# A change to a kernel

A Trainium2 kernel in raw Bass. Each change is traced through the code before it is run; then its result is given, and at the end why.

## The inputs

From the reference program:

~~~python
D_MODEL = 1024
BATCH = 1
SEQ = 128
DEPTH = 2
DEC_BATCH = 1
DEC_SEQ = 256
PAST_LEN = 128
GRID_W = 64
N_MIX = (DEPTH + 1) // 2
N_CONV = DEPTH // 2
MLA_HEADS = 8
MLA_NOPE = 64
MLA_ROPE = 32
MLA_V = 64
Q_LORA = 384
KV_LORA = 256
ROPE_BASE = 10000.0
Q_BLOCK = 128
RET_HEADS = 8
RET_DK = 64
RET_DV = 64
RET_CHUNK = 128
EVEN_SPLITS = (Q_LORA, KV_LORA, MLA_ROPE, RET_HEADS * RET_DK, RET_HEADS * RET_DK,
               RET_HEADS * RET_DV, RET_HEADS * RET_DV)
IN_EVEN = sum(EVEN_SPLITS)
MIX_WIDTH = MLA_HEADS * MLA_V + RET_HEADS * RET_DV
CONV_W = 3
D_FF = 2816
N_EXPERTS = 8
TOP_K = 2
D_FF_EXPERT = 2816
ALPHA = (2.0 * DEPTH) ** 0.25
BETA = (8.0 * DEPTH) ** -0.25
kernel_name = 'hybrid_mla_retention_shortconv_diffusion_step'
~~~

The reference program's inputs, by name, type and shape:

~~~text
x_prompt: float32 [1, 128, 1024]
x_sample: float32 [1, 256, 1024]
c: float32 [1, 1024]
cache_ckv: float32 [1, 1, 128, 256]
cache_kpe: float32 [1, 1, 128, 32]
state_ret_fwd: float32 [1, 1, 8, 64, 64]
state_ret_bwd: float32 [1, 1, 8, 64, 64]
c_ctx: float32 [1024]
w_mod: float32 [2, 1024, 6144]
b_mod: float32 [2, 6144]
ln_g: float32 [2, 2, 1024]
ln_b: float32 [2, 2, 1024]
w_in_mix: float32 [1, 1024, 2720]
q_a_gain: float32 [1, 384]
kv_a_gain: float32 [1, 256]
w_q_b: float32 [1, 384, 768]
w_kv_b: float32 [1, 256, 1024]
ret_decay_fwd: float32 [1, 8]
ret_decay_bwd: float32 [1, 8]
w_out_mix: float32 [1, 1024, 1024]
w_in_conv: float32 [1, 1024, 3072]
conv_w: float32 [1, 3, 1024]
w_out_conv: float32 [1, 1024, 1024]
ffn_gate: float32 [1, 1024, 2816]
ffn_up: float32 [1, 1024, 2816]
ffn_down: float32 [1, 2816, 1024]
router_w: float32 [1, 1024, 8]
router_b: float32 [1, 8]
exp_gate: float32 [1, 8, 1024, 2816]
exp_up: float32 [1, 8, 1024, 2816]
exp_down: float32 [1, 8, 2816, 1024]
~~~

## The kernel

This version passes the check below. Parts that the changes do not touch are left out, as marked.

~~~python
from contextlib import ExitStack
import numpy as np
import concourse.bass as bass
from concourse import mybir
from concourse.bass import ds
F32 = mybir.dt.float32
F32R = mybir.dt.float32r
I32 = mybir.dt.int32
ALU = mybir.AluOpType
ACT = mybir.ActivationFunctionType
AX = mybir.AxisListType.X
P = 128
D = 1024
KD = D // P
TILES = 3
T_ALL = TILES * P
PAST = 128
Q_LORA, KV_LORA, ROPE, NOPE, HEADS, DV = 384, 256, 32, 64, 8, 64
HD = HEADS * DV
KQ, KKV = Q_LORA // P, KV_LORA // P
IN_EVEN = Q_LORA + KV_LORA + ROPE + 4 * HD
FF = 2816
N_EXP = 8
# ... lines 24 to 28 left out
C_Q, C_KV, C_PE = 0, Q_LORA, Q_LORA + KV_LORA
C_RQ = C_PE + ROPE
C_RK, C_RV, C_RG = C_RQ + HD, C_RQ + 2 * HD, C_RQ + 3 * HD
PROJ_CHUNKS = [(0, C_RQ // 2), (C_RQ // 2, C_RQ // 2), (C_RQ, 512), (C_RK, 512), (C_RV, 512), (C_RG, 512)]
RET_CHUNKS = range(2, 6)
UNIT = 2048
RAW = 3
SPLIT = 3
AHEAD = 2
PAIR = 256
PAIRS = FF // PAIR
PHASE_PAIRS = [range(0, 6), range(6, PAIRS)]
PHASE_DOWN = [[2] * len(p) for p in PHASE_PAIRS]
WIDE = 2 * PAIR
CHUNK_PAIRS = [(0, 1), (2, 3), (4, 5), (6, 7), (8, 9), (10,)]
# ... lines 44 to 50 stand in the diff
MOD_IN_PROJ = [6, 7]
MOD_AFTER_PROJ = [8, 9]
# ... lines 53 to 61 left out
GATES = (4, 5, 10, 11, 16, 17)
MOD_POSTS = [sum(2 if MOD_CHUNKS[g][1] % 3 == 2 else 1 for g in MOD_ORDER[:i]) for i in range(len(MOD_ORDER) + 1)]
GATE_PLACE = [MOD_ORDER.index(g) for g in (4, 10, 16, 22)]
def _stream():
    out, at = [], {}
    def add(name, n, key=None):
        at[name if key is None else (name, key)] = len(out)
        out.extend((name, key, i) for i in range(n))
# ... lines 70 to 95 left out
    add("out1", 4)
    return out, at
# ... lines 98 to 104 stand in the diff
    return U_MOE + u
R_COND, R_QG, R_CONVW, R_BMOD = 0, 16, 19, 43
def _constants():
    i = np.arange(P, dtype=np.float32)
    row, col = i[:, None], i[None, :]
    parts = {}
# ... lines 111 to 140 left out
    at, cols = 0, {}
    for k, v in parts.items():
        cols[k] = (at, at + v.shape[1])
# ... lines 144 to 148 left out
def weight_unit(w, n, expert=None):
    def halves(mat, c0, width, k0, nk):
        half = (nk + 1) // 2
        src = mat.rearrange("(k p) n -> p k n", p=P)
        return [(b - a, src[:, k0 + a:k0 + b, c0:c0 + width]) for a, b in ((0, half), (half, nk))]
    def rows(mat, k0):
        src = mat.rearrange("(k p) n -> p k n", p=P)
        return [(1, src[:, k0 + a:k0 + a + 1, :]) for a in (0, 1)]
    def ffn(gate, up, down, i):
        for phase in (0, 1):
            pairs, downs = PHASE_PAIRS[phase], PHASE_DOWN[phase]
            if i < 2 * len(pairs):
                chunk = CHUNK_PAIRS[PHASE_CHUNKS[phase][i // 4]]
                c, k0 = chunk[0] * PAIR, 4 * (i % 2)
                if len(chunk) == 2:
                    return halves((gate, up)[i % 4 // 2], c, WIDE, k0, 4)
                return [(4, m.rearrange("(k p) n -> p k n", p=P)[:, k0:k0 + 4, c:c + PAIR]) for m in (gate, up)]
            i -= 2 * len(pairs)
            if i < len(downs):
# ... lines 168 to 174 stand in the diff
        return halves(w["w_mod"][layer], (2 * v + half) * 512, 512, 4 * i, 4)
    if name == "proj":
        c0, width = PROJ_CHUNKS[key[0]]
# ... lines 178 to 184 left out
    if name == "ffn":
        return ffn(w["ffn_gate"][0], w["ffn_up"][0], w["ffn_down"][0], key)
    if name == "conv":
# ... lines 188 to 194 stand in the diff
    return slice(0, first), slice(first, words)
def build(nc, t, outs):
    ctx = ExitStack()
    with ctx:
        sems = {}
        def sem(name):
            if name not in sems:
                sems[name] = ctx.enter_context(nc.semaphore(name))
            return sems[name]
        KB = 1024
        base = nc.sbuf_base
        base += (-base) % 64
        arena_bytes = nc.sbuf_usable_end - base - 256
        ctx.enter_context(nc.sbuf_tensor("arena", [P, (arena_bytes - 64) // 4], F32))
        at = [base + 64]
# ... lines 210 to 214 left out
        def place(name, shape, dtype, where, offset=0):
            return nc.alloc_sbuf_tensor_at(name, shape, dtype, offset=where + offset)
# ... lines 217 to 224 left out
        R_H, R_G, R_P, R_Y = region(24 * KB), region(24 * KB), region(36 * KB), region(12 * KB)
        R_S = region(9 * KB)
# ... lines 227 to 230 left out
        R_COND_T = region(4 * KB)
# ... lines 232 to 245 left out
        ident = cst("ident")
# ... lines 247 to 249 left out
        qnT = [place(f"qnT_{x}", [P, KQ, T_ALL], F32R, R_P, ret_cols + o * tile_bytes) for x, o in (("hi", 1), ("lo", 2))]
# ... lines 251 to 280 left out
        gT = [place(f"gT_{x}", [P, KD, T_ALL], F32R, R_G, o * KB) for x, o in (("hi", 0), ("lo", 12))]
# ... lines 282 to 285 left out
        m4_mid = [place(f"m4_mid_{x}", [P, 512], F32R, R_P, o * tile_bytes) for x, o in (("hi", 2), ("lo", 1))]
# ... lines 287 to 295 left out
        Y = place("Y", [P, TILES, D], F32, R_Y)
# ... lines 297 to 300 left out
        g_rows = place("g_rows", [P, D], F32, R_S, 4608)
# ... lines 302 to 305 left out
        y_dram = nc.dram_tensor("y_rows", [N_EXP * T_ALL, D], F32).ap()
        E = place("E", [P, 2, 3 * P], F32, R_Y, 6 * KB)
        ET = place("ET", [P, 2, 3 * P], F32, R_Y, 9 * KB)
        ckv_c = place("ckv_c", [P, KV_LORA], F32, R_S, 0)
# ... lines 310 to 317 stand in the diff
        ln_rows_late = place("ln_rows_late", [P, 2, D], F32, R_P, 27 * KB)
        posm = own("posm", [P, TILES, N_EXP + 1])
        wt = own("wt", [P, 2, TILES])
        y_at = own("y_at", [P, 2, TILES], I32)
        row_at = own("row_at", [P, 1], I32)
# ... lines 323 to 329 left out
        ps = ctx.enter_context(nc.psum_tensor("ps", [P, 8, 512], F32))
        block = ctx.enter_context(nc.Block())
        def val(k, per, e):
            return k if e is None else e * per + k
# ... lines 334 to 347 stand in the diff
            done = [0]
            def upto(n, ahead=AHEAD):
                while done[0] < min(n + ahead + 1, U_MOE + AHEAD + 1):
# ... lines 351 to 353 left out
        class Routed:
# ... lines 355 to 358 left out
                self.behind = [eng.alloc_register(f"{name}_{what}") for what in ("tiles", "parts")]
# ... lines 360 to 371 left out
            def by_tiles(self, e, expert):
# ... lines 373 to 382 left out
                with nc.body(f"{name}_more{e}", valid_engines=[self.kind]):
# ... lines 384 to 386 left out
                    with eng.Else():
                        expert(3, e, tiles0, parts0)
                        self.add(3)
                    eng.nop()
# ... lines 391 to 404 stand in the diff
        def product3(out, a, b, start, stop):
# ... lines 406 to 415 stand in the diff
            return m4_last[MOD_LAST.index(g)][:, :] if g in MOD_LAST else m4[:, :]
# ... lines 417 to 419 left out
        @block.sync
        def _(sp):
# ... lines 422 to 429 stand in the diff
                sp.dma_start(vec_rows[at:at + n, part, :], src).then_inc(sem(name), 16)
            rows(0, 8, 0, t["c_ctx"].rearrange("(r n) -> r n", n=P), "cond_in")
            rows(8, 8, 0, t["c"].rearrange("b (r n) -> (b r) n", n=P), "cond_in")
            sp.dma_start(const[:, :], t["const"]).then_inc(sem("const_in"), 16)
# ... lines 434 to 439 left out
            rows(80, 32, 1, t["ln_b"].rearrange("l s (r n) -> (l s r) n", n=P))
# ... lines 441 to 447 stand in the diff
                dst = outs[0][0] if i == 0 else outs[1][0, (i - 1) * P:i * P, :]
                sp.dma_start(dst, X[:, i, :]).then_inc(sem("y_stored"), 16)
            sp.wait_ge(sem("y_stored"), 16 * TILES)
# ... lines 451 to 456 left out
        def _(pool):
# ... lines 458 to 462 left out
            def get(dst, src, name):
                pool.dma_start(dst, src).then_inc(sem(name), 16)
            pool.wait_ge(sem("w_used"), 3)
            get(X[:, 0, :], t["x_prompt"][0], "x_in")
            get(X[:, 1:3, :], t["x_sample"][0].rearrange("(t p) d -> p t d", p=P), "x_in")
            pool.wait_ge(sem("w_used"), 2 * len(MOD_FIRST))
# ... lines 469 to 507 left out
            for k in range(4):
# ... lines 509 to 511 left out
                elif k == 3:
                    pool.wait_ge(sem("h_landed"), 16)
                    for e in range(1, N_EXP):
# ... lines 515 to 521 stand in the diff
                        pool.wait_ge(sem("by_lo"), KD)
                for j, name in enumerate(("ln_g", "ln_b")):
                    get((ln_rows, ln_rows, ln_rows_late, last_rows)[k][:, j, :], t[name][layer, sub].unsqueeze(0).broadcast_to([P, D]), "ln_rows_in")
# ... lines 525 to 538 left out
                        pool.wait_ge(sem("ln_rows_in"), 32 * (k + 1))
# ... lines 540 to 551 left out
        def _(pe):
            mm = nc.tensor.matmul
            pending = []
            def mod_products(g, halves=(0, 1)):
# ... lines 556 to 560 left out
                for half in halves:
                    w = Weights(pe, AT["mod", g] + half)
                    for k in range(4):
                        kc, cols = 4 * half + k, slice(k * 512, (k + 1) * 512)
# ... lines 565 to 895 left out
            def down(src, widths, unit, acc, tiles, first, last_phase, ready, e=None, by_tile=False, between=lambda: None):
# ... lines 897 to 918 left out
                for i in range(tiles):
                    at = k
# ... lines 921 to 947 left out
            for _ in down(mixT, [2] * 4, lambda j: U_OUT0 + j, all_banks, TILES, True, True, ready_mix, by_tile=True,
                          between=lambda: turn_x(1, (0,))):
                pass
            turn_x(1, (1,))
            def ffn(src, unit, tiles, e, before_unit=lambda u: None, before_tile=lambda u, i: None,
# ... lines 953 to 959 stand in the diff
                    pe.wait_ge(sem("prod_ready"), val(chunks0 + min(c // 2, CHUNKS - 1) + 1, per_chunk, e))
                    cols = c % 2 * PAIR
                    prev = c - 1 if tiles == 3 else c - 2
                    if e is None and c == PHASE_PAIRS[1][0]:
                        pe.wait_ge(sem("post_done"), MOD_POSTS[MOD_ORDER.index(MOD_IN_FFN[30])])
                    if pairs0 + prev >= 0 and prev >= 0:
                        pe.wait_ge(sem("pT_lo"), val(pairs0 + prev + 1, per, e))
                    for i in range(tiles):
                        b = (7 if i == 2 else 6) if tiles == 3 else 6 + c % 2
                        o = (i % 2) * PAIR
                        for j in (0, 1):
                            last = nc.tensor.transpose(ps[:, b, o + j * P:o + (j + 1) * P], prod[i][:, cols + j * P:cols + (j + 1) * P], ident)
                    last.then_inc(sem("pT_turned"), 1)
# ... lines 973 to 979 left out
                            pe.wait_ge(sem("sg_ready"), val(chunks0 + c, per_chunk, e))
# ... lines 981 to 1013 left out
                        pe.wait_ge(sem("prod_ready"), val(chunks0 + c + 1, per_chunk, e))
                    def ready(k):
                        if k % 2 == 0:
                            pe.wait_ge(sem("pT_lo"), val(pairs0 + pairs[0] + k // 2 + 1, per, e))
# ... lines 1018 to 1033 left out
                    pe.wait_ge(sem("pT_lo"), len(PHASE_PAIRS[0]) if u < 20 else PAIRS)
# ... lines 1035 to 1103 left out
            def gather(g, bank):
                pe.wait_ge(sem("sel_ready"), g + 1)
                for half in (0, 1):
                    cols = slice(half * 512, half * 512 + 512)
# ... lines 1108 to 1111 left out
                    last.then_inc(sem("g_out"), 1)
            def next_rows(g, bank):
                pe.wait_ge(sem("sel_ready"), g + 1)
                for i in range(TILES):
                    last = mm(ps[:, bank, 0:1], sel[:, i, :].bitcast(F32), cst("token")[:, i:i + 1],
                              start=i == 0, stop=i == TILES - 1)
                last.then_inc(sem("g_out"), 2)
            def turn_rows(g, bank, rows):
                for half in (0, 1):
                    pe.wait_ge(sem("g_in"), g * 2 + 2)
                    for k in range(4):
                        kc = 4 * half + k
                        last = nc.tensor.transpose(ps[:, bank + half, k * P:(k + 1) * P],
                                                   rows[:, kc * P:(kc + 1) * P], ident)
                    last.then_inc(sem("g_turned"), 1)
            gather(0, 4)
            mod_post(MOD_LAST[1], (0,))
            turn_rows(0, 4, g_rows)
            mod_post(MOD_LAST[1], (1,))
            pe.wait_ge(sem("counts_ready"), 1)
# ... lines 1132 to 1138 stand in the diff
                    if e:
                        pe.wait_ge(sem("y_staged"), tiles0)
                    for s in range(1, tiles):
                        g = tiles0 + s
                        gather(g, bank)
# ... lines 1144 to 1171 stand in the diff
        def _(act):
            split = splitter(lambda n: act_split(act, n))
# ... lines 1174 to 1178 left out
            def mod_copy(g):
                act.wait_ge(sem("w_used"), AT["mod", g] + 2)
                dst = gate_parts(g)[0] if g in GATES else mod_sums(g)
                nc.scalar.copy(dst, ps[:, 6, :]).then_inc(sem("m4_ready"), 1)
# ... lines 1183 to 1187 left out
            def modulate(norm, shift, scale, dst=None):
                for n in range(2 * TILES):
                    i, half = n // 2, n % 2
                    done = 2 * TILES * norm + n
                    cols = slice(i * P, (i + 1) * P)
# ... lines 1193 to 1225 left out
                act.wait_ge(sem("w_used"), n + 1)
# ... lines 1227 to 1263 left out
                    act.wait_ge(sem("w_used"), done + 1)
# ... lines 1265 to 1287 left out
                    act.wait_ge(sem("w_used"), AT["proj", (RET_CHUNKS[chunk], half)] + 1)
# ... lines 1289 to 1344 left out
            for i in range(TILES):
                act.wait_ge(sem("ret_out"), i + 1)
                nc.scalar.copy(mix[1][:, i, :], ps[:, 3 + i, :]).then_inc(sem("ret_in"), 1)
            def mix_hi(chunks):
                for k in chunks:
                    act.wait_ge(sem("mix_turned"), k + 1)
                    nc.scalar.copy(mixT[0][:, k, :], ps[:, 6 + k % 2, 0:T_ALL]).then_inc(sem("mixT_hi"), 1)
# ... lines 1352 to 1358 left out
            act.wait_ge(sem("folded"), 1)
            modulate(1, 2, 3)
# ... lines 1361 to 1367 stand in the diff
                    for i in range(tiles):
                        b = (7 if i == 2 else 6) if tiles == 3 else 6 + c % 2
                        o = (i % 2) * PAIR
                        last = nc.scalar.copy(prodT[0][:, k:k + 2, i * P:(i + 1) * P],
                                              ps[:, b, o:o + PAIR].rearrange("p (j n) -> p j n", j=2))
                    last.then_inc(sem("pT_hi"), 1)
                u = 0
                for phase in (0, 1):
                    waiting = []
                    for c in PHASE_CHUNKS[phase]:
                        wide = len(CHUNK_PAIRS[c]) == 2
                        for q in range(4 if wide else 2):
                            splits(u)
                            u += 1
                            if waiting:
                                hidden_hi(waiting.pop(0))
                            if q == 1:
                                act.wait_ge(sem("w_used"), val(unit(u - 1) + 1, FFN_UNITS, e))
                                n = WIDE if wide else PAIR
                                for i in range(tiles):
                                    last = nc.scalar.activation(prod[i][:, 0:n], ps[:, i, 0:n], ACT.Silu)
                                last.then_inc(sem("sg_ready"), 1)
                        waiting = list(CHUNK_PAIRS[c])
                    for d_ in range(len(PHASE_DOWN[phase])):
                        splits(u)
                        u += 1
                        if waiting:
                            hidden_hi(waiting.pop(0))
                    after_phase(phase, u)
            def dense_phase(phase, u):
                if phase == 0:
                    act.wait_ge(sem("w_used"), dense_unit(u - 1) + 1)
# ... lines 1400 to 1422 left out
                            act.wait_ge(sem("w_used"), unit + 1)
# ... lines 1424 to 1450 left out
            def rows_in(g, bank, rows):
                for half in (0, 1):
                    act.wait_ge(sem("g_out"), g * 2 + (half + 1))
                    nc.scalar.copy(rows[:, 512 * half:512 * half + 512], ps[:, bank + half, :]).then_inc(sem("g_in"), 1)
            def gathered_hi(g, bank, s):
                for half in (0, 1):
                    act.wait_ge(sem("g_turned"), g * 2 + (half + 1))
                    nc.scalar.copy(gT[0][:, 4 * half:4 * half + 4, s * P:(s + 1) * P],
                                   ps[:, bank + half, :].rearrange("p (k n) -> p k n", k=4)).then_inc(sem("g_hi"), 1)
            rows_in(0, 4, g_rows)
            gathered_hi(0, 4, 0)
            act.wait_ge(sem("h_landed"), 16)
            act.wait_ge(sem("y_filled"), 16 * N_EXP)
# ... lines 1464 to 1502 stand in the diff
        def _(dve):
            split = splitter(lambda n: dve_split(dve, n))
# ... lines 1505 to 1512 left out
            def gate_lo(g):
                if g not in low_part_done:
                    hi, lo = gate_parts(g)
                    dve.wait_ge(sem("m4_ready"), MOD_ORDER.index(g) + 1)
                    tt(lo, ps[:, 6, :], hi.bitcast(F32), ALU.subtract).then_inc(sem("m4_lo"), 1)
                    low_part_done.add(g)
            def mod_out(g, conds=(0, 1)):
                layer, v, half = MOD_CHUNKS[g]
                posts = MOD_POSTS[MOD_ORDER.index(g)]
                if v % 3 == 2:
# ... lines 1523 to 1526 left out
                    for cond in conds:
                        dve.wait_ge(sem("post_ready"), posts + cond + 1)
                        cols = slice(half * 512, half * 512 + 512)
                        bias = gate_bias_mid if g in MOD_MID else gate_bias_last if g in MOD_LAST else gate_bias
                        bank = 7 - cond if g in GATES else 7
                        tt(gate_bc[:, cond, cols], ps[:, bank, :], bias[:, cols], ALU.add).then_inc(sem("post_done"), 1)
                else:
# ... lines 1534 to 1536 left out
                    src = ps[:, 7, 0:8].rearrange("p (k c) -> p k c", c=2)
# ... lines 1538 to 1560 left out
                dve.wait_ge(sem("ln_rows_in"), 32 * (k + 1))
                tt(X[:, i, :], X[:, i, :], rows[:, 0, :], ALU.mult).then_inc(sem("x_scaled"), 1)
                dve.wait_ge(sem("x_scaled"), TILES * k + i + 1)
                tt(X[:, i, :], X[:, i, :], rows[:, 1, :], ALU.add).then_inc(sem("x_full"), 1)
# ... lines 1565 to 1578 left out
                        dve.wait_ge(sem("x_full"), TILES * (k - 1) + i + 1)
# ... lines 1580 to 1589 left out
                        dve.wait_ge(sem("ln_rows_in"), 32 * (k + 1))
# ... lines 1591 to 1619 left out
                        dve.wait_ge(sem("w_used"), last_unit + 1)
# ... lines 1621 to 1821 left out
            def mix_lo(chunks):
                for k in chunks:
                    dve.wait_ge(sem("mixT_hi"), k + 1)
                    tt(mixT[1][:, k, :], ps[:, 6 + k % 2, 0:T_ALL], mixT[0][:, k, :].bitcast(F32), ALU.subtract).then_inc(sem("mixT_ready"), 1)
# ... lines 1826 to 1833 left out
            acc = lambda i: ps[:, 2 * i:2 * i + 2, :]
            layer_norm(0, acc, sums_ready(0, U_OUT0 + 3))
# ... lines 1836 to 1842 stand in the diff
                    for i in range(tiles):
                        b = (7 if i == 2 else 6) if tiles == 3 else 6 + c % 2
                        o = (i % 2) * PAIR
                        last = tt(prodT[1][:, k:k + 2, i * P:(i + 1) * P],
                                  ps[:, b, o:o + PAIR].rearrange("p (j n) -> p j n", j=2),
                                  prodT[0][:, k:k + 2, i * P:(i + 1) * P].bitcast(F32), ALU.subtract)
                    last.then_inc(sem("pT_lo"), 1)
                u = 0
                for phase in (0, 1):
                    waiting = []
                    for c in PHASE_CHUNKS[phase]:
                        wide = len(CHUNK_PAIRS[c]) == 2
                        for _ in range(4 if wide else 2):
                            splits(u)
                            u += 1
                            if waiting:
                                hidden_lo(waiting.pop(0))
                        waiting = list(CHUNK_PAIRS[c])
                        dve.wait_ge(sem("sg_ready"), val(chunks0 + c + 1, per_chunk, e))
                        dve.wait_ge(sem("w_used"), val(unit(u - 1) + 1, FFN_UNITS, e))
                        for i in range(tiles):
                            up = ps[:, tiles + i, :] if wide else ps[:, i, PAIR:2 * PAIR]
                            n = WIDE if wide else PAIR
                            last = tt(prod[i][:, 0:n], prod[i][:, 0:n], up, ALU.mult)
                        last.then_inc(sem("prod_ready"), 1)
# ... lines 1868 to 1875 left out
                    dve.wait_ge(sem("w_used"), dense_unit(u - 1) + 1)
# ... lines 1877 to 1880 left out
                    dve.wait_ge(sem("x_full"), TILES)
# ... lines 1882 to 1921 left out
                                dve.wait_ge(sem("w_used"), unit + 1)
# ... lines 1923 to 1937 left out
                                dve.wait_ge(sem("w_used"), unit + 1)
# ... lines 1939 to 1990 left out
            def select(g, s, column):
                for i in range(TILES):
                    last = ts(sel[:, i, :], cst("iota"), float(s * P), posm[:, i, column], ALU.add, ALU.is_equal)
                last.then_inc(sem("sel_ready"), 1)
            def gathered_lo(g, bank, s):
                for half in (0, 1):
                    cols = slice(s * P, (s + 1) * P)
                    dve.wait_ge(sem("g_hi"), g * 2 + (half + 1))
                    tt(gT[1][:, 4 * half:4 * half + 4, cols], ps[:, bank + half, :].rearrange("p (k n) -> p k n", k=4),
                       gT[0][:, 4 * half:4 * half + 4, cols].bitcast(F32), ALU.subtract).then_inc(sem("g_lo"), 1)
# ... lines 2001 to 2013 left out
            dve.nop().then_inc(sem("y_at_ready"), 1)
            mod_out(MOD_LAST[1])
            gathered_lo(0, 4, 0)
# ... lines 2017 to 2061 stand in the diff
                chain(ts(y, y, wt[:, 0, i:i + 1], None, ALU.mult))
                chain(stt(y, y_two[:, i, :], wt[:, 1, i:i + 1], y, ALU.mult, ALU.add))
            layer_norm(3, lambda i: Y[:, i, :].rearrange("p (a n) -> p a n", a=2), combined)
# ... lines 2065 to 2085 left out
~~~

## The check

Each version is built for the chip and then run in the instruction-level simulator with its race detector on. The run must end, and the outputs must be finite and agree with the reference within bounds. A version can fail by a data race, a semaphore race, a deadlock, NaN or inf, wrong values, a read of memory that it has not written, or a refusal by the build. The simulator fills memory that was never written with NaN and refuses most reads of bytes that still belong to an earlier tile.

## Change 1, to the kernel above

~~~diff
--- before.py
+++ after.py
@@ -44,7 +44,30 @@
 PHASE_CHUNKS = [range(0, 3), range(3, 6)]
 CHUNKS = len(CHUNK_PAIRS)
 FFN_UNITS = 3 * PAIRS
-GATHER_AT = FFN_UNITS - 5
+EXP_CHUNKS = [(0, 1024), (1024, 896), (1920, 896)]
+EXP_GROUPS = [(2, 2, 2, 2), (1, 2, 2, 2), (2, 2, 2, 1)]
+EXP_ORDER = [(kind, c, i) for kind, c, part in
+             (("gate", 0, range(4)), ("up", 0, range(4)), ("gate", 1, range(4)), ("down", 0, range(4)), ("up", 1, range(4)),
+              ("gate", 2, range(4)), ("down", 1, range(2)), ("up", 2, range(4)), ("down", 1, range(2, 4)),
+              ("down", 2, range(4))) for i in part]
+EXP_UNITS = len(EXP_ORDER)
+EXP_BLOCKS = FF // P
+GROUPS = 4 * len(EXP_CHUNKS)
+def exp_at(kind, c, i=3):
+    return EXP_ORDER.index((kind, c, i))
+TURN_AT = {exp_at("gate", c + 1, i): [4 * c + i] for c in (0, 1) for i in range(4)}
+TURN_AT |= {exp_at("down", 1, 2): [8, 9], exp_at("down", 1, 3): [10, 11]}
+ROWS_AT, TURN_ROWS_AT = exp_at("up", 2, 0), EXP_UNITS - 3
+def group_blocks(g):
+    sizes = EXP_GROUPS[g // 4]
+    return sum(sizes[:g % 4]), sizes[g % 4]
+def turns_at(u, tiles):
+    groups = TURN_AT.get(u, [])
+    if tiles > 1 and u == exp_at("down", 1, 2):
+        return []
+    return TURN_AT[u - 1] + groups if tiles > 1 and u == exp_at("down", 1, 3) else groups
+def flat_banks(ps, base, first, n):
+    return ps.rearrange("p b n -> p (b n)")[:, 512 * base + first:512 * base + first + n]
 COUNT_AT = 8
 MOD_CHUNKS = [(layer, v, h) for layer in (0, 1) for v in range(6) for h in (0, 1)]
 MOD_FIRST = [0, 1, 2, 3]
@@ -98,7 +121,7 @@
 STREAM, AT = _stream()
 U_MOE = len(STREAM)
 U_KV, U_QA, U_QB, U_OUT0, U_OUT1 = (AT[x] for x in ("kv", "qa", "qb", "out0", "out1"))
-assert FFN_UNITS % RAW == 0 and FFN_UNITS % SPLIT == 0
+assert EXP_UNITS % RAW == 0 and EXP_UNITS % SPLIT == 0
 def dense_unit(u):
     return AT["ffn", u]
 def expert_unit(u):
@@ -168,7 +191,16 @@
                 return rows(down, 2 * pairs[0] + 2 * i)
             i -= len(downs)
     if n >= U_MOE:
-        return ffn(w["exp_gate"][0][expert], w["exp_up"][0][expert], w["exp_down"][0][expert], n - U_MOE)
+        kind, c, i = EXP_ORDER[(n - U_MOE) % EXP_UNITS]
+        c0, width = EXP_CHUNKS[c]
+        src = w[f"exp_{kind}"][0][expert].rearrange("(k p) n -> p k n", p=P)
+        if kind != "down":
+            return [(1, src[:, 2 * i + j:2 * i + j + 1, c0:c0 + width]) for j in (0, 1)]
+        first, blocks = group_blocks(4 * c + i)
+        first += c0 // P
+        if blocks == 2:
+            return [(1, src[:, first + j:first + j + 1, :]) for j in (0, 1)]
+        return [(1, src[:, first:first + 1, 512 * j:512 * j + 512]) for j in (0, 1)]
     name, key, i = STREAM[n]
     if name == "mod":
         layer, v, half = MOD_CHUNKS[key]
@@ -188,7 +220,11 @@
         return halves(w["w_in_conv"][0], (1, 2, 0)[key[1]] * D + key[0] * 256, 256, 0, KD)
     return rows(w["w_out_mix" if name == "out0" else "w_out_conv"][0], 2 * i)
 def unit_parts(n):
-    name, key, _ = STREAM[n] if n < U_MOE else ("moe", None, 0)
+    if n >= U_MOE:
+        kind, c, i = EXP_ORDER[(n - U_MOE) % EXP_UNITS]
+        half = EXP_CHUNKS[c][1] if kind != "down" else D // 2 * group_blocks(4 * c + i)[1]
+        return slice(0, half), slice(half, 2 * half)
+    name, key, _ = STREAM[n]
     first, words = {"qa": (2 * HD, KQ * HD), "qb": (2 * HEADS * ROPE, KQ * HEADS * ROPE)}.get(name, (UNIT // 2, UNIT))
     if name == "proj":
         first, words = (c * PROJ_CHUNKS[key[0]][1] for c in (2, 4))
@@ -310,8 +346,10 @@
         kv_gain = place("kv_gain", [P, KV_LORA], F32, R_S, 1 * KB)
         junk = place("junk", [P, Q_LORA], F32, R_G, 3 * KB)
         prod_dense = place("prod_dense", [P, 3, WIDE], F32, R_G, 18 * KB)
-        prod_exp = place("prod_exp", [P, 2, WIDE], F32, R_S)
-        prod_exp_more = place("prod_exp_more", [P, 1, WIDE], F32, R_COND_T, 1536)
+        prod_one = place("prod_one", [P, 1, D], F32, R_S)
+        prod_more = place("prod_more", [P, TILES, D], F32, R_P, 24 * KB)
+        oneT = [place(f"oneT_{x}", [P, EXP_BLOCKS, P], F32R, R_P, o * KB) for x, o in (("hi", 0), ("lo", 11))]
+        moreT = [place(f"moreT_{x}", [P, 8, T_ALL], F32R, R_P, o * KB) for x, o in (("hi", 0), ("lo", 12))]
         sel = place("sel", [P, TILES, P], F32R, R_COND_T)
         ret_s = place("ret_s", [P, 2, 4, P], F32, R_S)
         rank_tab = place("rank_tab", [P, 2, P], F32, R_P, 26 * KB)
@@ -334,14 +372,14 @@
         def act_split(act, n, e=None):
             s = n % SPLIT
             if n >= SPLIT:
-                act.wait_ge(sem("w_used"), val(n - SPLIT + 1, FFN_UNITS, e))
+                act.wait_ge(sem("w_used"), val(n - SPLIT + 1, EXP_UNITS, e))
             for part, cols in enumerate(unit_parts(n)):
-                act.wait_ge(sem(f"raw_landed{n % RAW}_{part}"), val(16 * (n // RAW + 1), 16 * FFN_UNITS // RAW, e))
+                act.wait_ge(sem(f"raw_landed{n % RAW}_{part}"), val(16 * (n // RAW + 1), 16 * EXP_UNITS // RAW, e))
                 nc.scalar.copy(w_hi[:, s, cols], raw[:, n % RAW, cols]).then_inc(sem("w_hi_ready"), 1)
         def dve_split(dve, n, e=None):
             s = n % SPLIT
             for part, cols in enumerate(unit_parts(n)):
-                dve.wait_ge(sem("w_hi_ready"), val(2 * n + part + 1, 2 * FFN_UNITS, e))
+                dve.wait_ge(sem("w_hi_ready"), val(2 * n + part + 1, 2 * EXP_UNITS, e))
                 nc.vector.tensor_tensor(w_lo[:, s, cols], raw[:, n % RAW, cols], w_hi[:, s, cols].bitcast(F32),
                                         ALU.subtract).then_inc(sem("w_ready"), 1)
         def splitter(one):
@@ -391,14 +429,14 @@
                     eng.br(f"{name}_next{e}")
                 nc.switch_bb(f"{name}_next{e}")
         def split_in_loop(eng, one, u, e):
-            if u + AHEAD < FFN_UNITS:
+            if u + AHEAD < EXP_UNITS:
                 if u:
                     one(eng, U_MOE + u + AHEAD, e)
             elif e < N_EXP - 1:
                 one(eng, U_MOE + u + AHEAD, e)
         class Weights:
             def __init__(self, pe, n, e=None):
-                pe.wait_ge(sem("w_ready"), val(2 * n + 2, 2 * FFN_UNITS, e))
+                pe.wait_ge(sem("w_ready"), val(2 * n + 2, 2 * EXP_UNITS, e))
                 self.hi, self.lo = w_hi[:, n % SPLIT, :], w_lo[:, n % SPLIT, :]
             def used(self, ins):
                 ins.then_inc(sem("w_used"), 1)
@@ -406,10 +444,12 @@
             nc.tensor.matmul(out, a[0], b[0], start=start, stop=False)
             nc.tensor.matmul(out, a[0], b[1], start=False, stop=False)
             return nc.tensor.matmul(out, a[1], b[0], start=False, stop=stop)
-        def hidden(e):
-            if e is None:
-                return [prod_dense[:, i, :] for i in range(TILES)]
-            return [prod_exp[:, 0, :], prod_exp[:, 1, :], prod_exp_more[:, 0, :]]
+        def hidden(tiles):
+            return (prod_one, oneT) if tiles == 1 else (prod_more, moreT)
+        def hidden_block(tiles, c, block):
+            return block + (EXP_CHUNKS[c][0] // P if tiles == 1 else 0)
+        def turn_place(tiles, g, i):
+            return (7 if i == 2 else 6) if tiles == 3 else 6 + g % 2, (i % 2) * PAIR
         def mod_sums(g):
             if g in MOD_MID:
                 return proj[:, 2, 0:HD]
@@ -422,8 +462,9 @@
             def load(n, e=None):
                 for (nk, src), (part, cols) in zip(weight_unit(t, n, e), enumerate(unit_parts(n))):
                     if n >= RAW:
-                        parts = part + 1 if cols.stop <= unit_parts(n - RAW)[part].stop else 2
-                        sp.wait_ge(sem("w_ready"), val(2 * (n - RAW) + parts, 2 * FFN_UNITS, e))
+                        prev = unit_parts(n - RAW + (EXP_UNITS if e and n - RAW < U_MOE else 0))
+                        parts = part + 1 if cols.stop <= prev[part].stop else 2
+                        sp.wait_ge(sem("w_ready"), val(2 * (n - RAW) + parts, 2 * EXP_UNITS, e))
                     dst = raw[:, n % RAW, cols].rearrange("p (k n) -> p k n", k=nk)
                     sp.dma_start(dst, src).then_inc(sem(f"raw_landed{n % RAW}_{part}"), 16)
             def rows(at, n, part, src, name="rows_in"):
@@ -441,7 +482,7 @@
             for n in range(1, U_MOE):
                 load(n)
             for e in range(N_EXP):
-                for u in range(FFN_UNITS):
+                for u in range(EXP_UNITS):
                     load(U_MOE + u, e)
             for i in range(TILES):
                 sp.wait_ge(sem(f"y_ready{i}"), 1)
@@ -515,7 +556,7 @@
                         pool.wait_ge(sem("row_ready"), e)
                         pool.indirect_dma_start(g_rows[:, :], None, h_dram, bass.IndirectOffsetOnAxis(row_at[:, 0:1], 0)
                                                 ).then_inc(sem("rows_landed"), 16)
-                    pool.wait_ge(sem("w_used"), U_MOE + (N_EXP - 1) * FFN_UNITS + 1)
+                    pool.wait_ge(sem("w_used"), U_MOE + (N_EXP - 1) * EXP_UNITS + 1)
                 else:
                     pool.wait_ge(sem("x_full"), TILES * k)
                     if k == 2:
@@ -953,7 +994,7 @@
                     after_unit=lambda u: None, after_phase=lambda phase: None, between=lambda: None):
                 pairs0, chunks0 = (0, 0) if e is None else (PAIRS, CHUNKS)
                 per, per_chunk = (None, None) if e is None else (PAIRS, CHUNKS)
-                prod = hidden(e)
+                prod = [prod_dense[:, i, :] for i in range(TILES)]
                 single = tiles == 1
                 acc = (lambda i, half: 2 + half) if single else all_banks
                 def turn_prod(c):
@@ -1132,7 +1173,7 @@
             route = Routed(pe, mybir.EngineType.PE, "pe")
             pe.wait_ge(sem("post_done"), MOD_POSTS[-1])
             def expert(tiles, e, tiles0, parts0):
-                bank = 6 if tiles == 3 else 4
+                bank, rows_bank = (6 if tiles == 3 else 4), (0, 4, 6)[tiles - 1]
                 pe.wait_ge(sem("g_hi"), tiles0 * 2 + 2)
                 pe.wait_ge(sem("g_lo"), tiles0 * 2 + 2)
                 if tiles > 1:
@@ -1144,28 +1185,88 @@
                         turn_rows(g, bank, g_rows_more)
                         pe.wait_ge(sem("g_hi"), g * 2 + 2)
                         pe.wait_ge(sem("g_lo"), g * 2 + 2)
-                def between(u):
+                prod, prodT_ = hidden(tiles)
+                turned, weighed, gated = PAIRS + e * GROUPS, CHUNKS + 2 * len(EXP_CHUNKS) * e, CHUNKS + len(EXP_CHUNKS) * e
+                def bank_of(kind, i):
+                    return {"gate": 0, "up": 2, "down": 4}[kind] if tiles == 1 else 2 * i
+                def turn_prod(g):
+                    c, (first, n) = g // 4, group_blocks(g)
+                    prev = g - 1 if tiles == 3 else g - 2
+                    pe.wait_ge(sem("prod_ready"), weighed + 2 * c + (1 if first + n <= 4 else 2))
+                    if prev >= 0:
+                        pe.wait_ge(sem("pT_lo"), turned + prev + 1)
+                    for i in range(tiles):
+                        b, o = turn_place(tiles, g, i)
+                        for j in range(n):
+                            last = nc.tensor.transpose(ps[:, b, o + j * P:o + (j + 1) * P],
+                                                       prod[:, i, (first + j) * P:(first + j + 1) * P], ident)
+                    last.then_inc(sem("pT_turned"), 1)
+                def banks_free(u, kind, c, i):
+                    if tiles == 1:
+                        if u == 2 and e:
+                            pe.wait_ge(sem("y_staged"), tiles0)
+                        if c and i == 0 and kind == "gate":
+                            pe.wait_ge(sem("sg_ready"), gated + c)
+                        if c and i == 0 and kind == "up":
+                            pe.wait_ge(sem("prod_ready"), weighed + 2 * c)
+                    elif i == 0 or u == exp_at("down", 1, 2):
+                        if kind == "gate" and c:
+                            pe.wait_ge(sem("prod_ready"), weighed + 2 * c)
+                        elif kind == "up":
+                            pe.wait_ge(sem("sg_ready"), gated + c + 1)
+                            if c == 1:
+                                pe.wait_ge(sem("y_part"), parts0 + tiles)
+                            elif c == 2:
+                                pe.wait_ge(sem("y_mid"), parts0 + tiles)
+                        elif kind == "down" and c < 2:
+                            if i == 0:
+                                pe.wait_ge(sem("sg_ready"), gated + c + 2)
+                            else:
+                                pe.wait_ge(sem("prod_ready"), weighed + 6)
+                for u, (kind, c, i) in enumerate(EXP_ORDER):
+                    banks_free(u, kind, c, i)
+                    w = Weights(pe, expert_unit(u), e)
+                    if kind == "down":
+                        first, n = group_blocks(4 * c + i)
+                        pe.wait_ge(sem("pT_lo"), turned + 4 * c + i + 1)
+                        begins = (u, 0) == (exp_at("down", 0, 0), 0) if tiles == 1 else u in (
+                            exp_at("down", 0, 0), exp_at("down", 1, 0), exp_at("down", 1, 2))
+                        ends = u == EXP_UNITS - 1 if tiles == 1 else u in (exp_at("down", 0), exp_at("down", 1, 1), EXP_UNITS - 1)
+                        for j in range(n):
+                            k = hidden_block(tiles, c, first + j)
+                            for s in range(tiles):
+                                for half in (0, 1):
+                                    cols = slice(j * D + half * 512, j * D + half * 512 + 512)
+                                    last = product3(ps[:, bank_of(kind, s) + half, :],
+                                                    [x[:, k, s * P:(s + 1) * P] for x in prodT_],
+                                                    (w.hi[:, cols], w.lo[:, cols]), begins and j == 0, ends and j == n - 1)
+                    else:
+                        width = EXP_CHUNKS[c][1]
+                        for s in range(tiles):
+                            for j in (0, 1):
+                                for half, n in ((0, 512), (1, width - 512)):
+                                    cols = slice(j * width + half * 512, j * width + half * 512 + n)
+                                    last = product3(ps[:, bank_of(kind, s) + half, 0:n],
+                                                    [x[:, 2 * i + j, s * P:(s + 1) * P] for x in gT],
+                                                    (w.hi[:, cols], w.lo[:, cols]), i + j == 0, i == 3 and j == 1)
+                    w.used(last)
+                    for g in turns_at(u, tiles):
+                        turn_prod(g)
                     if u == COUNT_AT:
                         route.load(e + 1)
-                    if e and tiles == 1 and u == 2:
-                        pe.wait_ge(sem("y_staged"), tiles0)
-                    elif e == N_EXP - 1:
-                        pass
-                    elif u == (GATHER_AT if tiles == 3 else GATHER_AT - 2):
-                        if tiles == 3:
-                            pe.wait_ge(sem("pT_lo"), val(PAIRS + PAIRS, PAIRS, e))
-                        next_rows(tiles0 + tiles, bank)
-                    elif u == GATHER_AT + 2:
+                    if e == N_EXP - 1:
+                        continue
+                    if u == (TURN_ROWS_AT - 1 if tiles == 3 else ROWS_AT):
+                        if tiles == 1:
+                            pe.wait_ge(sem("sg_ready"), gated + 3)
+                        elif tiles == 3:
+                            pe.wait_ge(sem("pT_lo"), turned + GROUPS)
+                        next_rows(tiles0 + tiles, rows_bank)
+                    elif u == TURN_ROWS_AT:
                         pe.wait_ge(sem("rows_landed"), 16 * (e + 1))
-                        turn_rows(tiles0 + tiles, bank, g_rows)
-                def sums_out(phase):
-                    if tiles == 1:
-                        return
-                    if phase == 0:
-                        pe.wait_ge(sem("y_part"), parts0 + tiles)
-                    else:
-                        pe.wait_ge(sem("y_staged"), tiles0 + (tiles - 1))
-                ffn(gT, expert_unit, tiles, e, after_unit=between, after_phase=sums_out)
+                        turn_rows(tiles0 + tiles, rows_bank, g_rows)
+                if tiles > 1:
+                    pe.wait_ge(sem("y_staged"), tiles0 + (tiles - 1))
             for e in range(N_EXP):
                 route.by_tiles(e, expert)
         @block.scalar
@@ -1361,7 +1462,7 @@
             def ffn(unit, tiles, e, splits, after_phase):
                 pairs0, chunks0 = (0, 0) if e is None else (PAIRS, CHUNKS)
                 per, per_chunk = (None, None) if e is None else (PAIRS, CHUNKS)
-                prod = hidden(e)
+                prod = [prod_dense[:, i, :] for i in range(TILES)]
                 def hidden_hi(c):
                     act.wait_ge(sem("pT_turned"), val(pairs0 + c + 1, per, e))
                     k = 2 * (c - PHASE_PAIRS[0 if c < 6 else 1][0])
@@ -1464,39 +1565,58 @@
             act.wait_ge(sem("counts_ready"), 1)
             route = Routed(act, mybir.EngineType.Activation, "act")
             def expert(tiles, e, tiles0, parts0):
-                bank = 6 if tiles == 3 else 4
+                bank, rows_bank = (6 if tiles == 3 else 4), (0, 4, 6)[tiles - 1]
                 if tiles > 1:
                     for s in range(1, tiles):
                         g = tiles0 + s
                         rows_in(g, bank, g_rows_more)
                         gathered_hi(g, bank, s)
-                def splits(u):
+                prod, prodT_ = hidden(tiles)
+                def hidden_hi(g):
+                    act.wait_ge(sem("pT_turned"), PAIRS + e * GROUPS + g + 1)
+                    first, n = group_blocks(g)
+                    k = hidden_block(tiles, g // 4, first)
+                    for i in range(tiles):
+                        b, o = turn_place(tiles, g, i)
+                        last = nc.scalar.copy(prodT_[0][:, k:k + n, i * P:(i + 1) * P],
+                                              ps[:, b, o:o + n * P].rearrange("p (j n) -> p j n", j=n))
+                    last.then_inc(sem("pT_hi"), 1)
+                def sums_at(u):
+                    act.wait_ge(sem("w_used"), val(expert_unit(u) + 1, EXP_UNITS, e))
+                for u, (kind, c, i) in enumerate(EXP_ORDER):
                     if u == COUNT_AT:
                         route.load(e + 1)
                     split_in_loop(act, act_split, u, e)
-                    if u == GATHER_AT + 3 and e < N_EXP - 1:
-                        gathered_hi(tiles0 + tiles, bank, 0)
-                def stage(phase, u):
-                    if tiles == 1 and phase == 0:
-                        return
-                    if e and (tiles == 1 or phase == 0):
+                    if u == TURN_ROWS_AT + 1 and e < N_EXP - 1:
+                        gathered_hi(tiles0 + tiles, rows_bank, 0)
+                    for g in turns_at(u, tiles):
+                        hidden_hi(g)
+                    if kind == "gate" and i == 3:
+                        sums_at(u)
+                        if tiles > 1 and e + c == 0:
+                            act.wait_ge(sem("x_full"), 3 * TILES)
+                        for s in range(tiles):
+                            n = EXP_CHUNKS[c][1]
+                            last = nc.scalar.activation(prod[:, s, 0:n], flat_banks(ps, 2 * s, 0, n), ACT.Silu)
+                        last.then_inc(sem("sg_ready"), 1)
+                    if tiles > 1 and u == exp_at("down", 0):
+                        if e:
+                            act.wait_ge(sem("y_landed"), tiles0 * 16)
+                        sums_at(u)
+                        for s in range(tiles):
+                            nc.scalar.copy(Y[:, s, :], flat_banks(ps, 2 * s, 0, D)).then_inc(sem("y_part"), 1)
+                if tiles == 1:
+                    if e:
                         act.wait_ge(sem("y_landed"), tiles0 * 16)
-                    if tiles == 1 or phase == 0:
-                        act.wait_ge(sem("w_used"), val(expert_unit(u), FFN_UNITS, e))
-                    for s in range(tiles):
-                        out = Y[:, s, :].rearrange("p (a n) -> p a n", a=2)
-                        if phase == 0:
-                            nc.scalar.copy(out, ps[:, 2 * s:2 * s + 2, :]).then_inc(sem("y_part"), 1)
-                            continue
-                        if tiles == 1:
-                            nc.scalar.copy(out, ps[:, 2:4, :]).then_inc(sem("y_staged"), 1)
-                        act.wait_ge(sem("y_staged"), tiles0 + (s + 1))
-                        at = e * T_ALL + s * P
-                        act.dma_start(y_dram[at:at + P, :], Y[:, s, :]).then_inc(sem("y_landed"), 16)
-                ffn(expert_unit, tiles, e, splits, stage)
+                    sums_at(EXP_UNITS - 1)
+                    nc.scalar.copy(Y[:, 0, :], flat_banks(ps, 4, 0, D)).then_inc(sem("y_staged"), 1)
+                for s in range(tiles):
+                    act.wait_ge(sem("y_staged"), tiles0 + (s + 1))
+                    at = e * T_ALL + s * P
+                    act.dma_start(y_dram[at:at + P, :], Y[:, s, :]).then_inc(sem("y_landed"), 16)
             for e in range(N_EXP):
                 route.by_tiles(e, expert)
-                split_in_loop(act, act_split, FFN_UNITS, e)
+                split_in_loop(act, act_split, EXP_UNITS, e)
             act.wait_ge(sem("y_landed"), route.so_far()[0] * 16)
             act.nop().then_inc(sem("y_all"), 1)
         @block.vector
@@ -1836,7 +1956,7 @@
             def ffn(unit, tiles, e, splits, after_phase):
                 pairs0, chunks0 = (0, 0) if e is None else (PAIRS, CHUNKS)
                 per, per_chunk = (None, None) if e is None else (PAIRS, CHUNKS)
-                prod = hidden(e)
+                prod = [prod_dense[:, i, :] for i in range(TILES)]
                 def hidden_lo(c):
                     dve.wait_ge(sem("pT_hi"), val(pairs0 + c + 1, per, e))
                     k = 2 * (c - PHASE_PAIRS[0 if c < 6 else 1][0])
@@ -2017,45 +2137,67 @@
             dve.wait_ge(sem("counts_ready"), 1)
             route = Routed(dve, mybir.EngineType.DVE, "dve")
             def expert(tiles, e, tiles0, parts0):
-                bank = 6 if tiles == 3 else 4
+                bank, rows_bank = (6 if tiles == 3 else 4), (0, 4, 6)[tiles - 1]
                 if tiles > 1:
                     for s in range(1, tiles):
                         g = tiles0 + s
                         dve.wait_ge(sem("g_out"), g * 2)
                         select(g, s, slice(e, e + 1))
                         gathered_lo(g, bank, s)
-                def splits(u):
+                prod, prodT_ = hidden(tiles)
+                rows_at = TURN_ROWS_AT - 1 if tiles == 3 else ROWS_AT
+                g_next = tiles0 + tiles
+                def hidden_lo(g):
+                    dve.wait_ge(sem("pT_hi"), PAIRS + e * GROUPS + g + 1)
+                    first, n = group_blocks(g)
+                    k = hidden_block(tiles, g // 4, first)
+                    for i in range(tiles):
+                        b, o = turn_place(tiles, g, i)
+                        part = (slice(None), slice(k, k + n), slice(i * P, (i + 1) * P))
+                        last = tt(prodT_[1][part], ps[:, b, o:o + n * P].rearrange("p (j n) -> p j n", j=n),
+                                  prodT_[0][part].bitcast(F32), ALU.subtract)
+                    last.then_inc(sem("pT_lo"), 1)
+                def sums_at(u):
+                    dve.wait_ge(sem("w_used"), val(expert_unit(u) + 1, EXP_UNITS, e))
+                def next_tile(u):
+                    if u == rows_at - 1:
+                        dve.wait_ge(sem("g_out"), g_next * 2)
+                        select(g_next, 0, slice(e + 1, e + 2))
+                    elif u == rows_at + 1:
+                        if e:
+                            dve.wait_ge(sem("rows_landed"), 16 * e)
+                        dve.wait_ge(sem("g_out"), g_next * 2 + 2)
+                        nc.vector.tensor_copy(row_at[:, :], ps[:, rows_bank, 0:1]).then_inc(sem("row_ready"), 1)
+                        dve.nop().then_inc(sem("g_in"), 2)
+                    if u == TURN_ROWS_AT + 1:
+                        gathered_lo(g_next, rows_bank, 0)
+                for u, (kind, c, i) in enumerate(EXP_ORDER):
                     if e == 0 and 1 <= u < TILES:
                         full_rows(2, u)
                     split_in_loop(dve, dve_split, u, e)
                     if u == COUNT_AT:
                         route.load(e + 1)
-                    g, at = tiles0 + tiles, (GATHER_AT if tiles == 3 else GATHER_AT - 2)
-                    if e == N_EXP - 1:
-                        pass
-                    elif u == at - 1:
-                        dve.wait_ge(sem("g_out"), g * 2)
-                        select(g, 0, slice(e + 1, e + 2))
-                    elif u == at + 1:
-                        if e:
-                            dve.wait_ge(sem("rows_landed"), 16 * e)
-                        dve.wait_ge(sem("g_out"), g * 2 + 2)
-                        nc.vector.tensor_copy(row_at[:, :], ps[:, bank, 0:1]).then_inc(sem("row_ready"), 1)
-                        dve.nop().then_inc(sem("g_in"), 2)
-                    elif u == GATHER_AT + 3:
-                        gathered_lo(g, bank, 0)
-                def way_back(phase, u):
-                    if tiles == 1 or phase == 0:
-                        return
-                    dve.wait_ge(sem("w_used"), val(expert_unit(u), FFN_UNITS, e))
-                    for s in range(tiles):
-                        dve.wait_ge(sem("y_part"), parts0 + (s + 1))
-                        y = Y[:, s, :].rearrange("p (a n) -> p a n", a=2)
-                        tt(y, ps[:, 2 * s:2 * s + 2, :], y, ALU.add).then_inc(sem("y_staged"), 1)
-                ffn(expert_unit, tiles, e, splits, way_back)
+                    if e < N_EXP - 1:
+                        next_tile(u)
+                    for g in turns_at(u, tiles):
+                        hidden_lo(g)
+                    if kind == "up" and i == 3:
+                        dve.wait_ge(sem("sg_ready"), CHUNKS + len(EXP_CHUNKS) * e + c + 1)
+                        sums_at(u)
+                        for first, n in ((0, 512), (512, EXP_CHUNKS[c][1] - 512)):
+                            for s in range(tiles):
+                                up = flat_banks(ps, 2 if tiles == 1 else 2 * s, first, n)
+                                last = tt(prod[:, s, first:first + n], prod[:, s, first:first + n], up, ALU.mult)
+                            last.then_inc(sem("prod_ready"), 1)
+                    if tiles > 1 and u in (exp_at("down", 1, 1), EXP_UNITS - 1):
+                        before, after = ("y_part", "y_mid") if u < EXP_UNITS - 1 else ("y_mid", "y_staged")
+                        sums_at(u)
+                        for s in range(tiles):
+                            dve.wait_ge(sem(before), parts0 + (s + 1))
+                            tt(Y[:, s, :], flat_banks(ps, 2 * s, 0, D), Y[:, s, :], ALU.add).then_inc(sem(after), 1)
             for e in range(N_EXP):
                 route.by_tiles(e, expert)
-                split_in_loop(dve, dve_split, FFN_UNITS, e)
+                split_in_loop(dve, dve_split, EXP_UNITS, e)
             def combined(i):
                 y = Y[:, i, :]
                 dve.wait_ge(sem(f"y_in{i}"), 32)
~~~

### Trace

1. Hunks in order.
- Constants: `GATHER_AT` goes; `EXP_ORDER`, `EXP_UNITS`, `GROUPS`, `TURN_AT`, `ROWS_AT`, `TURN_ROWS_AT` and helpers come.
- Assert now on `EXP_UNITS`.
- `weight_unit`, `unit_parts`: expert units as two row or column pieces.
- SBUF: `prod_one` (R_S), `prod_more`, `oneT`, `moreT` (R_P).
- `act_split`, `dve_split`, `split_in_loop`, `Weights`: counts by `EXP_UNITS`; `hidden`, `hidden_block`, `turn_place`.
- SP `load`: `prev`; pool `w_used` count.
- Dense `ffn` on three engines: `prod_dense` directly.
- PE, ACT, DVE `expert`: new loop, `rows_bank`, new semaphore `y_mid`.

2. Indices. Gate0 is 0-3, up0 4-7, gate1 8-11, down0 12-15, up1 16-19, gate2 20-23, down1 (0,1) 24-25, up2 26-29, down1 (2,3) 30-31, down2 32-35. `EXP_UNITS` = 36, divisible by 3. `ROWS_AT` = 26, `TURN_ROWS_AT` = 33. Groups 0-3 turn at 8-11, 4-7 at 20-23, 8-9 at 30, 10-11 at 31; for several tiles all four at 31. Group sums 8, 7, 7 match 1024, 896, 896 and total 22 blocks.

3. Slot arithmetic. `split_in_loop` calls unit `U_MOE + u + 2` for u = 1..35 and 36. At u = 34 the unit is `U_MOE + 36`, which `% EXP_UNITS` maps to gate0. With 36 divisible by 3, slot `n % 3` and `raw_landed` value `16 * (n // 3 + 1) + 192e` equal those of the SP load of unit 0 of expert e+1. Parts reach at most 2048 words, equal to `UNIT`.

4. Could a load overwrite `raw` still being split? For e ≥ 1, u < 3, `prev` is unit 33..35 of the previous expert; the wait value `2(n-3) + parts + 72e` names that unit. Unit 35 has one block: parts 0:512, 512:1024. Gate0 unit 2 part 0 stops at 1024 > 512, so `parts = 2`. Unit 12 part 0 (stop 1024) over unit 9 (stop 896) also takes 2. Narrow over wide: unit 8 part 0 stops at 896 ≤ 1024 and waits for one part; part 1, 896:1792, waits for two. Covered.

5. `prod_ready` counts. The dense pass posts 6; each expert posts two per chunk, so `weighed = 6 + 6e`. Chunk 1 groups (first, n) are (0,1), (1,2), (3,2), (5,2): sums 1 and 3 take the first post (columns 0:512), sum 5 the second. Correct. `sg_ready` base 6 + 3e and `pT_*` base 11 + 12e agree on all three engines.

6. One tile, banks. Gate 0-1, up 2-3, down 4-5, turns 6/7, `rows_bank` 0. Gate1 at u = 8 waits `sg_ready ≥ gated + 1`; up1 at 16 waits `weighed + 2`. Silu of chunk 1 rewrites `prod_one` at ACT u = 11 after `hidden_hi(3)` waited `pT_turned`, so the transposes of chunk 0 are complete. `next_rows` at 26 writes bank 0 after `sg_ready ≥ gated + 3`. `turn_rows` at 33 follows `g_in`, posted by a `nop` behind the `row_at` copy, but also `rows_landed`, which follows `row_ready` on the copy itself. The next gate0 waits `g_hi` and `g_lo`. Down at u = 12 of the next expert follows `y_staged ≥ tiles0` at u = 2. Bank 6 reuse by group 0 across experts: the down at 35 waited `pT_lo ≥ turned + 12`.

7. One tile, deadlock? PE u = 30 needs `pT_lo` of group 6 (made at 22), then `turn_prod(8)` needs `weighed + 5`, posted at DVE u = 29 after `w_used` of unit 29. DVE u = 29 first splits unit 31, needing `w_used` of unit 28. No cycle. At ACT u = 34, the split of unit 36 needs unit 33 used, then `gathered_hi` needs `g_turned`, issued right after 33. PE u = 32 needs `pT_lo` group 8 from DVE u = 30, which needs ACT u = 30, which needs only `w_used` 29 and the turn after 30. It proceeds.

8. Several tiles, accumulators. Tile s uses banks 2s, 2s+1 for every kind. Up waits the Silu, gate c waits `weighed + 2c`, down0 at 12 waits `gated + 2`, up1 waits `y_part`, down1 at 24 waits `gated + 3`, up2 waits `y_mid`, u = 30 waits `weighed + 6`. `begins` at 12, 24, 30 and `ends` at 15, 25, 35 give three groups, summed as copy, add, add. Each bank holds one group, so a `start` clears no other group's bits, the case that the Trainium skill, page "PSUM — Partial Sum Buffer", warns of.

9. `moreT` reuse. Group 4 writes block 0 after the turn at u = 20, behind downs 12-15 on PE. Groups 8-11 write blocks 0-6; down1 units 30, 31 read blocks 3-6. `turns_at` defers all four until after 31, and `pT_turned` rides on a transpose, a matmul form; matmuls complete in program order by the Trainium skill, page "TensorE: Matmul & The Clock Gate". For three tiles `turn_prod(9)` waits `pT_lo` of group 8, handled in ACT and DVE u = 31 loops in the same order; their splits of unit 33 need only unit 30 used.

10. End of a several-tile expert. PE waits `y_staged ≥ tiles0 + tiles - 1`. The last tile's banks 2(tiles-1) may still be read by DVE. A following one-tile expert writes banks 0-1 at u = 0, 1; its `w_ready` for unit 2 comes from the DVE split at u = 36, after the adds, and `u == 2` waits `y_staged ≥ tiles0`. Up on banks 2-3 starts at u = 4. A following multi-tile expert waits `y_staged ≥ tiles0` first. No overlap is left.

11. Same-engine neighbours on ACT. At one tile the copy to `Y` follows `y_landed ≥ tiles0 * 16`, and the DMA waits `y_staged`. On DVE the `Y` adds wait `y_part`, then `y_mid`.

12. New SBUF placements. `oneT` spans 0-22 KB of R_P (22 × 128 × 4 = 11264 bytes each), `moreT` 0-24 KB, `prod_more` 24-36 KB, all inside 36 KB. `prod_more` covers `ln_rows_late` (27-35 KB) and `rank_tab` (26-27 KB). `full_rows(2, u)` reads `ln_rows_late` at u = 1, 2 of expert 0; `act.wait_ge(sem("x_full"), 3 * TILES)` guards the first Silu, and if expert 0 has one tile, DVE order plus later `pT_hi`/`pT_lo` chains put those reads first. `prod_one` takes bytes 0-4096 of R_S, as `prod_exp` did, below `g_rows` at 4608.

13. Does `moreT` or `prod_more` hit another live buffer? The placements of `g_rows_more`, `last_rows`, `y_two` and the old `prodT` are left out, as are the readers of `rank_tab`; no claim is made. `last_rows` loads during the last expert, after `w_used ≥ U_MOE + 7 × 36 + 1`, so its place matters.

14. Banks 4-7 at expert 0. `mod_post(MOD_LAST[1])` uses bank 7 and PE waits `post_done ≥ MOD_POSTS[-1]` before the loop. Banks 4-5 from `turn_rows(0, 4, …)` are freed by `g_hi`, `g_lo`. Two tiles: `next_rows` at 26 uses bank 4, apart from 0-3 and 6-7. Three tiles: it follows `pT_lo ≥ turned + 12` on bank 6.

15. Operands. `flat_banks` reads 896 or 1024 fp32 along one partition across two banks, contiguous in `ps`. Matmul outputs are 512 or 384 columns within a bank. Each DVE op takes one PSUM input.

16. Weighing. No printed line gives a certain fault; counts, banks and slots agree for all three branches. The riskiest new access is the Silu into `prod_more` over `ln_rows_late`, closed by the `x_full` wait; next is the deferred write to `moreT`, closed by `turns_at`. A race with an unprinted buffer in R_P stays possible. The forecast is a pass.

Verdict before the run: it passes the check (chance of passing: 66 in 100).

### Result

The version passed the check. It also gave the right result on a Trainium2 chip.

## Why change 1 passed

A near version failed with a data race:

~~~text
RaceCondition: Single-core race (core 0)
WRITE(prod_more_147) without proper synchronization with prior op READ(ln_rows_late_155) which is DVE instruction #771, but this WRITE is only synchronized with DVE instructions through #770.
Prior Instruction I-40384 : DVE TensorTensor wait:S[ln_rows_in]>=96 out=[dt.float32@X_52_set+2048:[[3072, 128], [1, 1024]]] in=[dt.float32@X_52_set+2048:[[3072, 128], [1, 1024]], dt.float32@ln_rows_late_155_set:[[2048, 128], [1, 1024]]] op=AluOpType.mult  update:S[x_scaled]++1
[cut]
~~~

From that version to this one:

~~~diff
--- before.py
+++ after.py
@@ -1594,4 +1594,6 @@
                     if kind == "gate" and i == 3:
                         sums_at(u)
+                        if tiles > 1 and e + c == 0:
+                            act.wait_ge(sem("x_full"), 3 * TILES)
                         for s in range(tiles):
                             n = EXP_CHUNKS[c][1]
~~~

The change places `prod_more` at `R_P, 24 * KB` with 3 × 1024 × 4 bytes, so bytes 24-36 KB. `ln_rows_late` sits at `R_P, 27 * KB` with 8 KB, so 27-35 KB. The old `prod_exp` and `prod_exp_more` lay in R_S and R_COND_T, so the kernel before the change had no such overlap.

DVE still reads `ln_rows_late` inside expert 0, through `full_rows(2, u)` at u = 1 and 2, while ACT writes `prod_more` with the Silu at u = 3. The message names this pair: WRITE(prod_more_147) against the multiply I-40384, which waits `ln_rows_in` ≥ 96 = 32 × 3 (k = 2) and works on X at +2048, tile 2. That is the u = 2 trip.

The write was ordered only with DVE instructions through #770, likely the split of unit 3 (`u + AHEAD` at u = 1), which reaches ACT through `w_ready` and `w_used`. DVE issues `full_rows(2, 2)` right after that split.

The rule comes from the message and the Trainium skill, page "Trainium Architecture — The Big Picture": engines are ordered only through semaphores. The line `act.wait_ge(sem("x_full"), 3 * TILES)` waits for 9, likely the add of tile 2 at k = 2; that add itself waits `x_scaled` from the multiply, so both reads are complete. What the near version does on a chip is not shown.

The trace in hindsight. Step 12 decided it: it found the overlap and the `x_full` wait. Step 7 recounts correctly: unit 30 is down (1, 2), group 6, turned at 22, and unit 32 needs group 8. Step 9 also holds: groups 6 and 7 give (3,2) and (5,2), so units 30 and 31 read blocks 3-6. Step 12 rested on the left-out head of `full_rows` for which rows k = 2 reads; the message confirms `ln_rows_late`. Step 13 rested on left-out placements; the run raised no race there, for the tile counts these inputs route to. Other branches: not shown run.

To carry over. When a change places a buffer at a new offset of a shared SBUF region, list every tensor over those bytes and find the semaphore from its last reader to the first new write. A weight-stream wait covers only the instructions issued before the increment that meets it.
